# A change to a kernel

A Trainium2 kernel in raw Bass. Each change is traced through the code before it is run; then its result is given, and at the end why.

## The inputs

From the reference program:

~~~python
D_MODEL = 1024
BATCH = 1
SEQ = 256
DEPTH = 1
HG_HEADS = 8
HG_DK = 128
HG_DV = D_MODEL // HG_HEADS
HG_CHUNK = 32
NSA_HEADS = 8
NSA_GROUPS = 2
NSA_REP = NSA_HEADS // NSA_GROUPS
NSA_DK = 128
NSA_DV = 128
CMP_BLOCK = 32
CMP_STRIDE = 16
CMP_HIDDEN = 128
SLC_BLOCK = 64
SLC_TOPK = 16
WINDOW = 512
Q_BLOCK = 64
FORCE_SCORE = 1e4
REL_BUCKETS = 32
REL_MAX_DIST = 128
N_GROUPS = 4
EXP_PER_GROUP = 8
N_EXPERTS = N_GROUPS * EXP_PER_GROUP
TOPK_IN_GROUP = 2
D_EXPERT = D_MODEL // 2
MOE_BLOCK = 128
ALPHA = (2 * DEPTH) ** 0.25
BETA = (8 * DEPTH) ** -0.25
SPLITS = (HG_HEADS * HG_DK, HG_HEADS * HG_DK, HG_HEADS * HG_DV, HG_HEADS * HG_DV,
          NSA_HEADS * NSA_DK,
          NSA_GROUPS * NSA_DK, NSA_GROUPS * NSA_DV,
          NSA_GROUPS * NSA_DK, NSA_GROUPS * NSA_DV,
          NSA_GROUPS * NSA_DK, NSA_GROUPS * NSA_DV,
          3 * NSA_HEADS, D_MODEL, D_MODEL)
D_IN = sum(SPLITS)
N_MEM = 256
HEAD_DIM = 64
ATT_HEADS = 4
CONV_WIDTH = 384
def setup_inputs(seed=0):
    out = dict(first_inputs(seed))
    for name, value in second_inputs(seed + 1).items():
        if name != "x":
            out[name + "_2"] = value
    return out
def setup_inputs(seed=0):
    import zlib
    import numpy as np
    out = dict(_drawn_inputs(seed))
    spreads = {}
    factors = {'b_in': 4.49,
     'hg_lb_logits': 2.859,
     'hg_norm_w': 3.356,
     'cmp_pos_k': 8.0,
     'cmp_w1_k': 3.097,
     'cmp_b1_k': 64.0,
     'cmp_pos_v': 7.038,
     'cmp_b1_v': 8.0,
     'router_grp_b': 8.0,
     'router_exp_b': 3.375,
     'norm_mem_g_2': 8.0,
     'conv_b_2': 25.287,
     'conv_ln_b_2': 51.697,
     'k_k_2': 43.848,
     'lnx_g_2': 13.402,
     'lnx_b_2': 64.0,
     'conv_ln_g_2': 8.0,
     'k_a_2': 2.706,
     'norm_ffn_g_2': 6.839,
     'r_k_2': 2.795}
    for name, (base, spread) in spreads.items():
        noise = np.random.default_rng([zlib.crc32(name.encode()), seed]).standard_normal(out[name].shape)
        drawn = base * np.exp(spread * noise) if base else spread * noise
        out[name] = __import__('jax').numpy.asarray(drawn.astype(out[name].dtype))
    for name, factor in factors.items():
        out[name] = (out[name] * factor).astype(out[name].dtype)
    return out
~~~

## The kernel

This version passes the check below. Parts that the changes do not touch are left out, as marked.

~~~python
from contextlib import ExitStack
import numpy as np
import concourse.bass as bass
from concourse import mybir
F32 = mybir.dt.float32
ALU = mybir.AluOpType
ACT = mybir.ActivationFunctionType
AX = mybir.AxisListType
P = 128
D = 1024
KC = D // P
T = 256
TT = T // P
# ... lines 14 to 17 left out
BANKS = 8
# ... lines 19 to 27 left out
def pack(parts):
    cols, at = {}, 0
    for k, v in parts.items():
        cols[k] = (at, v.shape[1])
        at += v.shape[1]
    return cols, np.concatenate([v.astype(np.float32) for v in parts.values()], 1)
# ... lines 34 to 60 left out
def scan_masks():
    t = np.arange(P)
    i, j = (t % CHUNK)[:, None], np.arange(CHUNK)[None, :]
    parts = {"bone": t[:, None] // 64 == t[None, :] // 64, "slot": np.tile(np.arange(CAP), (P, 1)),
             "eye32": i == j, "eye64": (t % 64)[:, None] == np.arange(64)[None, :]}
    for d, late in enumerate((i < j, i > j)):
        parts[f"strictT{d}"] = late
        parts[f"uptoT{d}"] = late | (i == j)
        for m in MERGES:
            parts[f"mergeT{m}_{d}"] = -1.0 * ((i // (2 * m) == j // (2 * m)) & (i // m != j // m) & late)
    return pack(parts)
CST, CST_A = constants()
MSK, MSK_A = scan_masks()
UP0 = 4
VA = dict(b=0, mg=52, l0=68, l1=76, hgn=84, nmix=92, nmem=100, nffn=108)
VB = dict(mu0=0, mu1=12, w0=24, a0=30, kk=36, ka=39, rk=42, lxg=45, lxb=48, cb=51, cg=54, cbb=57, b1k=60, b1v=61)
VROWS = (116, 62, 93, 64)
N_VEC = 23
PLAN1 = [("mod", 1), ("hT", 4), ("modc", 1), ("cols", 4), ("rel", 1), ("q", 4), ("f", 4), ("v", 4), ("g", 4), ("nq", 4),
# ... lines 80 to 87 stand in the diff
SPREAD = ("v", "g", "kvs", "kvw")
PLAN2 = [("h3T", 4), ("in2", 6), ("in2b", 2), ("w0", 2), ("w1", 2), ("gg", 2), ("a0", 2), ("a1", 2),
         ("kks", 2), ("vt", 2), ("ca", 1), ("bon", 2), ("qa", 1), ("matt", 14),
         ("gn1", 2), ("y2", 4), ("gn2", 2), ("h4T", 8), ("scoreT", 1), ("aff", 1), ("affT", 1), ("rankT", 1)]
def build(nc, A, out):
    with ExitStack() as ctx:
        def sb(name, n):
            return ctx.enter_context(nc.sbuf_tensor(name, [P, n], F32))
        sems = {}
        def S(name):
            if name not in sems:
                sems[name] = ctx.enter_context(nc.semaphore(name))
            return sems[name]
# ... lines 101 to 113 left out
        ps = ctx.enter_context(nc.psum_tensor("ps", [P, BANKS * 512], F32))
# ... lines 115 to 120 left out
        def v3(ap, b):
            return ap.rearrange("p (b c) -> p b c", b=b)
# ... lines 123 to 134 left out
        def J(name, i=0):
            return plan[name] + i
        def bank(j, n=512, rows=P):
            return ps[0:rows, (j % BANKS) * 512:(j % BANKS) * 512 + n]
        full = [S(f"bank{b}_full") for b in range(BANKS)]
        free = [S(f"bank{b}_free") for b in range(BANKS)]
        def is_full(eng, j):
            eng.wait_ge(full[j % BANKS], j // BANKS + 1)
        def is_out(eng, j):
            eng.wait_ge(free[j % BANKS], j // BANKS + 1)
        def all_out(eng, name, n):
            for i in range(n):
                is_out(eng, J(name, i))
        def frees(ins, j):
            return ins.then_inc(free[j % BANKS], 1)
# ... lines 150 to 197 left out
        def last_job(n):
# ... lines 199 to 211 left out
            return J(*{"kvs": ("vs", 1), "kvw": ("vw", 1), "cw2": ("vcmp", 0), "mem": ("vm1", 0), "router": ("logitT", 0),
# ... lines 213 to 255 left out
        g1row, g2row = v3(arena(5)[:, 0:1024], 1), v3(brow[:, 0:1024], 1)
        lnr = v3(arena(1), 2)
        tmp = arena(4)[:, 0:512]
        h2 = v3(arena(8), TT)
# ... lines 260 to 265 left out
        modc2 = st[:, 0:16]
# ... lines 267 to 310 left out
        logitT = arena(4)[0:36, 0:256]
# ... lines 312 to 314 left out
        lg, oh4, el2, oh1, oh2, comb = (small(o, n) for o, n in ((0, 36), (72, 4), (80, 32), (144, 32), (208, 32), (272, 32)))
        rt_exp = small(336, 4)
        gmax, gkm, m1, m2, rt_d = (rt[:, 856 + 2 * i:858 + 2 * i] for i in range(5))
        combT = arena(4)[0:NE1, 0:256]
        chosen, ones1, place = (arena(6)[0:NE1, 256 * i:256 * i + 256] for i in range(3))
        rank1, most = v3(rt[:, 872:936], TT), rt[0:1, 936:937]
        onep1, gatep1 = v3(arena(7), TT), v3(arena(5), TT)
# ... lines 322 to 333 left out
        def is_compact(eng):
            eng.wait_ge(S("spread_ready"), 1)
# ... lines 336 to 339 left out
        memn, memT = v3(arena(3), TT), v3(arena(7), KC)
        xn2 = v3(arena(6), TT)
        kmT, vm = v3(vv[:, 0:512], 2), v3(vv[:, 512:1024], 2)
# ... lines 343 to 539 left out
        def _(pool):
# ... lines 541 to 609 left out
            def gather1(turn, at):
                late = not isinstance(turn, int)
                cols = bass.ds(turn * CAP1 + CAP1 * at, CAP1) if late else slice(CAP1 * at, CAP1 * at + CAP1)
# ... lines 613 to 618 left out
            with pool.If(fits > 0):
                pool.wait_ge(S("spread_ready"), 2)
# ... lines 621 to 648 left out
            all_out(pool, "a1", 2)
# ... lines 650 to 662 left out
            all_out(pool, "in2b", 2)
# ... lines 664 to 690 left out
            all_out(pool, "h4T", 8)
            load(fg[0], A["final_norm_g_2"][0, 0:512].partition_broadcast(P), "fg_loaded")
            pool.wait_ge(S("onehot_ready"), 2)
            with pool.Fori(0, NE2 // 4) as i:
                for j in range(4):
                    pool.wait_ge(S("turned2"), i * 4 + (j + 1))
                    for t in range(TT):
                        ins = nc.gpsimd.tensor_copy(gateR2[:, t], mid(gatep[:, t, bass.ds(i * 128 + 32 * j, 32)], 4))
# ... lines 699 to 701 left out
        def _(act):
# ... lines 703 to 711 left out
            def parts(j, dst, i):
                is_full(act, j)
                frees(nc.scalar.copy(dst[:, i // 2, (i % 2) * 512:(i % 2) * 512 + 512], bank(j)), j)
# ... lines 715 to 722 left out
            for i, r in enumerate(VROWS):
                is_full(act, J("cols", i))
                frees(nc.scalar.copy(colv[:, i * 128:i * 128 + r], bank(J("cols", i), r)), J("cols", i))
            all_out(act, "cols", 4)
            is_full(act, J("rel"))
            frees(nc.scalar.copy(relsb, bank(J("rel"), rows=HEADS)), J("rel"))
            act.wait_ge(S("lb_logit"), 1)
            nc.scalar.activation(lb, lb, ACT.Sigmoid).then_inc(S("lb_sigmoid"), 1)
            def pair(job, j, dst, func, stack_col):
                is_full(act, job)
                for i in range(2):
                    ins = nc.scalar.activation(dst[:, 2 * j + i, :], v3(bank(job), 2)[:, i, :], func,
                                               bias=col(0, stack_col + 2 * j + i))
                frees(ins, job)
# ... lines 737 to 761 left out
            for i in range(2):
# ... lines 763 to 765 left out
                frees(nc.scalar.copy(hpart[:, i, :], bank(J("part", i), P)), J("part", i))
# ... lines 767 to 771 left out
            frees(nc.scalar.copy(kcmp, bank(J("kcmp"), 30)), J("kcmp"))
            is_full(act, J("vcmp"))
            frees(nc.scalar.copy(vcmp, v3(bank(J("vcmp"), 256, NBLK), 2)), J("vcmp"))
            for j in range(4):
# ... lines 776 to 778 left out
                for t in range(TT):
                    ins = nc.scalar.copy(KT[:, t, 2 * j * P:(2 * j + 2) * P].rearrange("p (h n) -> p h n", h=2),
                                         v4(bank(J("KT", j)), 2, 2)[:, :, t, :])
                frees(ins, J("KT", j))
            for h in range(HEADS):
# ... lines 784 to 788 left out
                ins = nc.scalar.copy(O[:, :, h, :], v3(bank(jO(h), 256), TT))
# ... lines 790 to 809 left out
            def carry(h):
                j = jT(h, 0)
                is_full(act, j)
                nc.scalar.copy(arena(1)[:, (h % 2) * 1024:(h % 2) * 1024 + 256], bank(j, 256))
                frees(nc.scalar.copy(arena(1)[0:NBLK, (h % 2) * 1024 + 256:(h % 2) * 1024 + 512],
                                     ps[0:NBLK, (j % BANKS) * 512 + 256:(j % BANKS) * 512 + 512]), j)
                j = jT(h, 1)
                is_full(act, j)
                frees(nc.scalar.copy(arena(1)[:, (h % 2) * 1024 + 512:(h % 2) * 1024 + 1024], bank(j)), j)
                j = jT(h, 2)
                is_full(act, j)
                frees(nc.scalar.copy(ONT[:, h, :], bank(j, 256)), j)
# ... lines 822 to 828 left out
            for i in range(2):
                parts(J("g1b", i), g1row, i)
            for j in range(4):
                is_full(act, J("memT", j))
                for i in range(2):
                    ins = nc.scalar.activation(memT[:, 2 * j + i, :], v3(bank(J("memT", j)), 2)[:, i, :], ACT.Copy,
                                               scale=col(0, VA["nmem"] + 2 * j + i))
                frees(ins, J("memT", j))
            def memory_values(t):
# ... lines 838 to 846 stand in the diff
                for i in range(2):
                    k = 2 * j + i
# ... lines 849 to 865 stand in the diff
                    act.wait_ge(S("up_full"), turn * 4 + (4 * at + f + 1))
                    if not isinstance(turn, int) or at > 0:
                        act.wait_ge(S("hid_ready"), turn * 4 + (4 * (at - 1) + f + 1))
                    nc.scalar.activation(silu[:, f, :], ps[:, f * 512:f * 512 + 256], ACT.Silu)\
                        .then_inc(S("silu_ready"), 1)
            fits = is_compact(act)
            with act.If(fits > 0):
                for b in range(BANKS):
                    act.sem_inc(free[b], 2)
                def gathered(g):
                    act.wait_ge(S("comb1_full"), g)
                    for k in range(4):
                        ins = nc.scalar.activation(XE1[:, k, :], ps[:, 1024 + 128 * k:1152 + 128 * k], ACT.Identity,
                                                   bias=modc2[:, k:k + 1], scale=modc2[:, 8 + k:9 + k])
                    ins.then_inc(S("xe1_ready"), 1)
                def silu1(turn, at):
                    act.wait_ge(S("sum1_ready"), turn + (at + 1))
                    nc.scalar.activation(sg1, sum1[0:32], ACT.Silu).then_inc(S("silu1_ready"), 1)
                def turned_out(turn, at):
                    m = at % 2
                    act.wait_ge(S("turned1"), turn + (at + 1))
                    nc.scalar.copy(HT1, ps[:, m * 512:m * 512 + 512]).then_inc(S("hidT1_ready"), 1)
                gathered(1)
                silu1(0, 0)
                for at in range(3):
                    turned_out(0, at)
                    silu1(0, at + 1)
                with act.Fori(0, NE1 // 4 - 1) as i:
                    gathered(i + 2)
                    for at in range(4):
                        turned_out(i * 4, 3 + at)
                        silu1(i * 4, 4 + at)
                turned_out(0, NE1 - 1)
            with act.If(fits < 1):
                act.wait_ge(S("spread_ready"), 2)
                for i in range(16):
                    is_full(act, J("comb", i))
                    frees(nc.scalar.copy(WB[:, 2 * i:2 * i + 2, :], v3(bank(J("comb", i)), 2)), J("comb", i))
# ... lines 904 to 907 left out
            last_sums = ps[:, 3072:4096]
# ... lines 909 to 924 left out
            for j in range(6):
                is_full(act, J("in2", j))
                frees(nc.scalar.copy(PR[:, 2 * j:2 * j + 2, 1:257], v3(bank(J("in2", j)), 2)), J("in2", j))
# ... lines 928 to 932 left out
            nc.scalar.copy(CA[:, 2, :], b[0][:, 0, :])
# ... lines 934 to 936 left out
            def low_rank(name, dst, func, stack_col):
                for i in range(2):
                    j = J(name, i)
                    is_full(act, j)
                    for c in range(2 * i, min(3, 2 * i + 2)):
                        o = bank(j)[:, (c % 2) * 256:(c % 2) * 256 + 256]
                        if func is None:
                            ins = nc.scalar.copy(dst[:, c, :], o)
# ... lines 945 to 966 left out
            for t in range(TT):
                is_full(act, J("vt", t))
                frees(nc.scalar.copy(VTOK[:, t, :], bank(J("vt", t), 384)), J("vt", t))
# ... lines 970 to 972 left out
            frees(nc.scalar.copy(CA[:, 0:2, :], v3(bank(J("ca")), 2)), J("ca"))
            is_full(act, J("qa"))
            frees(nc.scalar.copy(qa, v3(bank(J("qa")), 2)), J("qa"))
# ... lines 976 to 982 left out
            def mcarry(h):
                is_full(act, jM(f"T{h}"))
                frees(nc.scalar.copy(mprobT(h), v3(bank(jM(f"T{h}")), TT)), jM(f"T{h}"))
            def mout(i):
                is_full(act, jM(f"O{i}"))
                frees(nc.scalar.copy(MIX[:, i, :], bank(jM(f"O{i}"), 256)), jM(f"O{i}"))
# ... lines 989 to 1007 left out
            for p, pair in enumerate(PAIRS):
                for d, t in pair:
                    act.wait_ge(S("tok_full"), 6 * p + 3 * d + 1)
                    nc.scalar.copy(RHS[d][:, :, 0:64], v3(dbank(d, 2, 0, 384), 6)).then_inc(S("tok_out"), 1)
                    for i, (b, dst) in enumerate(((3, PTOK), (0, KTOK))):
                        act.wait_ge(S("tok_full"), 6 * p + 3 * d + i + 2)
                        nc.scalar.copy(dst[d], dbank(d, b, 0, 384)).then_inc(S("tok_out"), 1)
                for d, t in pair:
                    act.wait_ge(S("rhs_full"), 6 * p + d + 1)
                    nc.scalar.copy(RHS[d][:, :, 64:128], v3(dbank(d, 0, 0, 384), 6)).then_inc(S("solve_out"), 1)
                for lev in range(4):
                    for d, t in pair:
                        act.wait_ge(S("lev_full"), 16 * p + 4 * lev + 2 + d + 1)
                        nc.scalar.copy(X[d], dbank(d, 3, 192, 192)).then_inc(S("x_out"), 1)
# ... lines 1022 to 1029 left out
                for s in range(NC4):
                    n = NC4 * p + s
                    for d, t in pair:
# ... lines 1033 to 1035 left out
                        nc.scalar.copy(HS[d][(n + 1) % 2], v3(dbank(d, chunk_at(d, s), 192, 192), 3))\
# ... lines 1037 to 1056 left out
            frees(nc.scalar.copy(scoreT, bank(J("scoreT"), T, NE2)), J("scoreT"))
# ... lines 1058 to 1060 left out
            frees(nc.scalar.copy(work, bank(J("affT"), T, NE2)), J("affT"))
            act.wait_ge(S("router_bias_loaded"), 48)
            with act.Fori(0, NE2 // 4) as i:
                act.wait_ge(S("xe_full"), i + 1)
                for k in range(4):
                    ins = nc.scalar.activation(XE[:, k, :], ps[:, 1024 + 128 * k:1152 + 128 * k], ACT.Copy,
                                               scale=nffn8[:, k:k + 1])
                ins.then_inc(S("xe_ready"), 1)
                for j in range(4):
                    act.wait_ge(S("up2_tiles"), i * 8 + (2 * j + 2 + UP0))
                    nc.scalar.activation(hid2, ps[0:64, (j % 2) * 512:(j % 2) * 512 + 512], ACT.Silu)\
                        .then_inc(S("silu2_ready"), 1)
                    act.wait_ge(S("turned2"), i * 4 + (j + 2))
                    nc.scalar.copy(HT2, ps[:, (j % 2) * 512:(j % 2) * 512 + 512]).then_inc(S("hidT_ready"), 1)
                    act.wait_ge(S("down2_tiles"), i * 8 + (2 * j + 2))
                    nc.scalar.copy(YE, ps[:, 1024:1536]).then_inc(S("ye_ready"), 1)
            act.wait_ge(S("sum1_done"), NE2)
            nc.scalar.activation(XE[:], v3(ps[:, 3072:4096], KC), ACT.Square, accum_out=mv[:, 1, 0:1])\
                .then_inc(S("squared"), 1)
        @block.tensor
        def _(pe):
            turn = [0]
            def job(name, i=0):
                return start(J(name, i))
            def start(j):
                assert j == turn[0], (j, turn[0], plan)
                turn[0] += 1
                if j >= BANKS:
                    pe.wait_ge(free[j % BANKS], j // BANKS)
                return j
            def fills(ins, j):
                ins.then_inc(full[j % BANKS], 1)
# ... lines 1093 to 1102 left out
            def mm(o, lhsT, rhs, start=True, stop=True):
                return nc.tensor.matmul(o, lhsT, rhs, start=start, stop=stop)
# ... lines 1105 to 1151 left out
            def mod_rows(name, i0):
                for i in range(2):
                    j = job(name, i)
                    fills(mm(bank(j), C("fold")[:, i0 + i:i0 + i + 1].to_broadcast([P, P]), mod2), j)
# ... lines 1156 to 1172 left out
            j = job("rel")
            fills(mm(bank(j, rows=HEADS), rel, onehot), j)
            all_out(pe, "hT", 4)
# ... lines 1176 to 1200 left out
            j = job("gate")
# ... lines 1202 to 1205 left out
            for i in range(2):
                n = tile("cw1")
                pe.wait_ge(S("blocks_ready"), i + 1)
                j = job("part", i)
                for p in range(32):
                    q = p % 4
                    ins = mm(bank(j, P)[32 * q:32 * q + 32, :], blocks[i][:, 30 * p:30 * p + 32],
                             slot(n, (32, 128))[:, p, :], p < 4, p >= 28)
                fills(ins, j)
            for i in range(2):
                is_out(pe, J("part", i))
                j = job("hid", i)
                fills(mm(bank(j, 30), hpart[:, i, :], C("fold")), j)
            n = tile("cw2")
            is_out(pe, J("hid", 0))
            j = job("kcmp")
            fills(mm(bank(j, 30), slot(n, (2, 128))[:, 0, :], h1[:, 0, :]), j)
            is_out(pe, J("hid", 1))
            j = job("vcmp")
            for g in range(2):
                ins = mm(bank(j, rows=NBLK)[:, g * P:(g + 1) * P], h1[:, 1, g * NBLK:(g + 1) * NBLK],
# ... lines 1227 to 1229 left out
            for jj in range(4):
                j = job("KT", jj)
# ... lines 1232 to 1236 left out
            for jj in range(4):
                j = job("att", jj)
                for c in range(2):
                    for t in range(TT):
                        h = 2 * jj + c
                        ins = mm(v4(bank(j), 2, 2)[:, c, t, :], KI[:, h, t * P:(t + 1) * P], Q[:, h, t * P:(t + 1) * P])
                fills(ins, j)
            def updates(h):
                pe.wait_ge(S("vm_ready"), 2 * (h + 1))
                if h == 0:
                    all_out(pe, "KT", 4)
                for t in range(TT):
                    j = start(jU(h, t))
                    fills(mm(bank(j), KT[:, t, h * P:(h + 1) * P], VM[:, h % 2, t].rearrange("p c v -> p (c v)")), j)
# ... lines 1251 to 1275 left out
            def scores(h):
                g = h // 4
                j = start(jS(h, 0))
                for t in range(TT):
                    ins = mm(bank(j)[:, NBLK * t:NBLK * t + NBLK], NQ[:, h, t * P:(t + 1) * P],
                             kcmp[:, g * NBLK:(g + 1) * NBLK])
                fills(ins, j)
                for t in range(TT):
                    j = start(jS(h, 1 + t))
                    n = P * (t + 1)
                    for i, k in enumerate((ks, kw)):
                        ins = mm(bank(j)[:, i * n:(i + 1) * n], NQ[:, h, t * P:(t + 1) * P], k[:, g, 0:n])
# ... lines 1288 to 1292 left out
            def weigh(h):
# ... lines 1294 to 1311 left out
                parts = [[(vs[0][0], probT(h, 0)), (vs[1][0], probT(h, 1)),
# ... lines 1313 to 1315 left out
                for t in range(TT):
                    for i, (a, b) in enumerate(parts[t]):
                        ins = mm(bank(j)[:, t * P:(t + 1) * P], a, b, i == 0, i == len(parts[t]) - 1)
                fills(ins, j)
            all_out(pe, "nq", 4)
# ... lines 1321 to 1324 left out
            all_out(pe, "vs", 2)
            all_out(pe, "vw", 2)
# ... lines 1327 to 1338 left out
            all_out(pe, "OHT", 4)
# ... lines 1340 to 1346 left out
            mod_rows("g1b", 0)
# ... lines 1348 to 1352 left out
                        n_out.append(tile("wout"))
                    ins, j = token_half("y", 2 * t + half, slot(n_out[half], (8, 512)), 0, 512, MT, t)
                    fills(ins, j)
            def logits(name, turned, wt, n, per=2):
                j = job(name)
                for k in range(KC):
                    if k % per == 0:
                        is_out(pe, J(turned, k // per))
                    ins = mm(bank(j, T, n), wt[:, k, :], hT[:, k, :], k == 0, k == KC - 1)
# ... lines 1362 to 1373 stand in the diff
                for k in range(k0, k1):
# ... lines 1375 to 1380 stand in the diff
                for k in range(KC):
                    o = (k % 2) * 256 + t * P
                    ins = nc.tensor.transpose(bank(js[k // 2])[:, o:o + P], h2[:, t, k::KC], ident)
# ... lines 1384 to 1412 stand in the diff
            with pe.If(fits > 0):
                for b in range(BANKS):
                    pe.sem_inc(full[b], 2)
            with pe.If(fits < 1):
                for i in range(16):
                    j = job("comb", i)
                    for k in range(2):
                        e = 2 * i + k
                        ins = mm(bank(j)[:, k * 256:k * 256 + 256], ident[0:NE1, e:e + 1].to_broadcast([NE1, P]), combT)
                    fills(ins, j)
                for b in range(4, 8):
                    is_out(pe, max(J("comb", i) for i in range(16) if J("comb", i) % BANKS == b))
                    nc.tensor.matmul(ps[:, b * 512:b * 512 + 512], zeros[:, 0:P], zeros, start=True,
                                     stop=True, skip_group_check=True)
            for b in range(BANKS):
                j = max(q for q in range(turn[0]) if q % BANKS == b)
                is_out(pe, j)
            def arrived1(turn, pos):
                if pos in (4, 5):
                    pe.wait_ge((down_loaded, up_loaded)[pos - 4][0], 16)
                else:
                    n = N1 + ring1(pos)
                    pe.wait_ge(loaded[n % RING], (0 if isinstance(turn, int) else turn * 8) + load_count(n))
            def up(turn, at, pos):
                a, b = tile_at1(pos, (8, 512)), tile_at1(pos + 1, (8, 512))
                late = not isinstance(turn, int)
                for m in (0, 1):
                    arrived1(turn, pos + m)
                for f in range(4):
                    if late or at > 0:
                        pe.wait_ge(S("hid_ready"), turn * 4 + (4 * (at - 1) + f + 1))
                    for half, wt in enumerate((a, b)):
                        for k in range(KC):
                            ins = mm(ps[:, f * 512 + half * 256:f * 512 + half * 256 + 256],
                                     wt[:, k, f::4], hT[:, k, :], k == 0, k == KC - 1)
                    ins.then_inc(S("up_full"), 1)
            def down(turn, at, pos):
                wt = tile_at1(pos, (4, 1024))
                arrived1(turn, pos)
                for f in range(4):
                    pe.wait_ge(S("hid_ready"), turn * 4 + (4 * at + f + 1))
                    for t in range(TT):
                        for half in range(2):
                            b = 4 + 2 * t + half
                            ins = nc.tensor.matmul(ps[:, b * 512:b * 512 + 512],
# ... lines 1458 to 1461 left out
            def up_compact(turn, at, pos):
# ... lines 1463 to 1466 left out
                for k in range(4):
                    for q in range(4):
                        kk = 4 * (q // 2) + k
                        ins = mm(ps[32 * q:32 * q + 32, (at % 2) * 512:(at % 2) * 512 + 512], XE1[:, kk, 32 * (at % 4):32 * (at % 4) + 32],
                                 wt[q % 2][:, kk, :], k == 0, k == 3)
                ins.then_inc(S("up_full"), 4)
            def down_compact(turn, at, pos):
                u = ps[:, (at % 2) * 512:(at % 2) * 512 + 512]
# ... lines 1475 to 1485 left out
                for i in range(2):
                    for half in range(2):
                        for two in range(2):
                            q, f = 2 * half + two, 2 * two + i
                            ins = mm(ps[32 * q:32 * q + 32, 1024:1536], HT1[:, 32 * f:32 * f + 32],
                                     wt[:, f, half * 512:half * 512 + 512], i == 0, i == 1)
                ins.then_inc(S("down1_full"), 1)
                pe.wait_ge(S("ye1_out"), turn + (at + 1))
                for t in range(TT):
                    for half in range(2):
                        b, r = 4 + 2 * t + half, slice(64 * half, 64 * half + 64)
# ... lines 1497 to 1511 stand in the diff
                pe.wait_ge(S("spread_ready"), 3)
                for b in range(4, 8):
                    nc.tensor.matmul(ps[:, b * 512:b * 512 + 512], alpha_eye,
                                     x[:, (b - 4) // 2, b % 2 * 512:b % 2 * 512 + 512], start=True,
                                     stop=True, skip_group_check=True)
                down_compact(0, 0, 4)
                up_compact(0, 2, 5)
                down_compact(0, 1, 7)
                up_compact(0, 3, 8)
                down_compact(0, 2, 10)
                with pe.Fori(0, NE1 // 4 - 1) as i:
                    gather(i + 1)
# ... lines 1524 to 1528 left out
            def all_experts():
# ... lines 1530 to 1541 left out
                pe.sem_inc(S("first_done"), NE1)
# ... lines 1543 to 1548 left out
            for i in range(3):
                n = tile("in2")
                for c in range(2):
                    products(job("in2", 2 * i + c), slot(n, (8, 512)), 256 * c, hT, "h3T" if i + c == 0 else None)
# ... lines 1553 to 1560 left out
            for name, m, rows, src in (("w0", 0, slice(0, 64), 9), ("w1", 0, slice(64, 128), 9), ("gg", 2, slice(0, P), 11),
                                       ("a0", 1, slice(0, 64), 10), ("a1", 1, slice(64, 128), 10)):
                for i in range(2):
                    j = job(name, i)
                    for c in range(2 * i, min(3, 2 * i + 2)):
                        ins = mm(bank(j)[:, (c % 2) * 256:(c % 2) * 256 + 256], up2[rows, m, c * P:(c + 1) * P],
# ... lines 1567 to 1569 left out
            def block_sums(name, src):
                for i in range(2):
                    j = job(name, i)
                    for c in range(2 * i, min(3, 2 * i + 2)):
                        ins = mm(bank(j)[:, (c % 2) * 256:(c % 2) * 256 + 256], msk("bone"), src[:, c, :])
# ... lines 1575 to 1577 left out
            for t in range(TT):
                j = job("vt", t)
# ... lines 1580 to 1584 left out
            products(job("ca"), slot(n, (8, 512)), 256, hT)
            pe.wait_ge(S("bonus_terms"), 4)
            block_sums("bon", BON)
            products(job("qa"), slot(n, (8, 512)), 0, hT)
            is_out(pe, J("km"))
            is_out(pe, J("vm0"))
            is_out(pe, J("vm1"))
            is_out(pe, J("qa"))
            def mscore(h):
                j = start(jM(f"S{h}"))
                r = slice(64 * (h % 2), 64 * (h % 2) + 64)
                for t in range(TT):
                    ins = mm(v3(bank(j), TT)[:, t, :], qa[r, h // 2, t * P:(t + 1) * P], kmT[r, h // 2, :])
# ... lines 1598 to 1605 left out
            def mweigh(i):
# ... lines 1607 to 1609 left out
                for h in (2 * i, 2 * i + 1):
                    for m in range(TT):
                        ins = mm(bank(j, 256)[64 * (h % 2):64 * (h % 2) + 64, :], vm[:, m, 64 * h:64 * h + 64],
                                 mprobT(h)[:, m, :], m == 0, m == TT - 1)
                fills(ins, j)
            def conv(c):
# ... lines 1616 to 1619 left out
                for s in range(8):
                    for q in range(4):
                        g = 4 * c + q
                        ins = mm(bank(j)[32 * q:32 * q + 32, (c % 2) * 256:(c % 2) * 256 + 256], taps[g > 4][:, 8 * g + s - (40 if g > 4 else 0), :],
# ... lines 1624 to 1627 left out
            def channel_sums(name, src):
                j = start(jM(name))
                for c in range(3):
                    ins = mm(bank(j, 256), ones_square, src[:, c, :], c == 0, c == 2)
# ... lines 1632 to 1647 left out
            prior = [max(q for q in range(turn[0]) if q % BANKS == b) for b in range(BANKS)]
# ... lines 1649 to 1661 left out
            def pair_products(p, d, i):
# ... lines 1663 to 1670 left out
                for pc in range(3):
                    for c in range(NC4):
                        tc = slice(32 * c, 32 * c + 32)
                        for par in range(2):
                            r = slice(64 * par, 64 * par + 64)
# ... lines 1676 to 1679 left out
            def bonus(p, d, t):
                pe.wait_ge(S("prod_out"), 8 * p + 2 + 2 * d + 2)
                for h in range(HEADS6):
                    for c in range(NC4):
                        tc = slice(32 * c, 32 * c + 32)
# ... lines 1685 to 1687 left out
            def merge_first(p, d, lev):
                pe.wait_ge(S("om_out"), lev * 2 + (14 * p + 4 + d + 1))
                pe.wait_ge(S("x_out"), lev * 2 + (10 * p + d + 1))
                pe.sem_inc(S("level_begun"), 1)
# ... lines 1692 to 1696 left out
            def merge_second(p, d, lev):
                pe.wait_ge(S("lev_out"), lev * 4 + (16 * p + d + 1))
                pe.sem_inc(S("level_begun"), 1)
# ... lines 1700 to 1839 left out
            pe.sem_inc(S("up2_tiles"), UP0)
            pe.sem_inc(S("turned2"), 1)
# ... lines 1842 to 1890 left out
        def _(dve):
# ... lines 1892 to 1935 left out
            def mod_columns(j, dst, shift, scale):
# ... lines 1937 to 1941 left out
                dve.sem_inc(S("modc_ready"), 1)
# ... lines 1943 to 1974 left out
            def rows_added(name, i, dst, row):
# ... lines 1976 to 1979 left out
                for t in range(TT):
# ... lines 1981 to 1984 left out
                    dve.sem_inc(S("bias_added"), 1)
# ... lines 1986 to 2003 left out
            all_out(dve, "q", 4)
# ... lines 2005 to 2015 left out
            for h in range(HEADS):
# ... lines 2017 to 2019 left out
                for t in range(TT):
# ... lines 2021 to 2035 left out
                    if t == 1:
                        dve.sem_inc(free[j % BANKS], 1)
# ... lines 2038 to 2098 left out
            for i in range(4):
                j = J("br", 4 + i)
                is_full(dve, j)
                c = slice(2 * i, 2 * i + 2)
# ... lines 2103 to 2121 left out
            all_out(dve, "g1b", 2)
            def residual(j, gate, t, half, src):
                c = slice(half * 512, half * 512 + 512)
# ... lines 2125 to 2131 left out
            for t in range(TT):
# ... lines 2133 to 2144 left out
                ts(h2[:, t, :], x[:, t, :], mv[:, t, 0:1], rstd[:, t:t + 1], ALU.subtract, ALU.mult)\
                    .then_inc(S("h2_ready"), 1)
            m = v3(bank(J("modc2"), 16), KC)
            mod_columns(J("modc2"), [modc2[:, 0:8], modc2[:, 8:16]], m[:, :, 0], m[:, :, 1])
            modulated("h2T", modc2)
            say(nc.vector.memset(zeros, 0.0), "zeros_ready")
            j = J("route")
# ... lines 2152 to 2182 left out
            say(tt(comb, oh1, oh2, ALU.add), "comb_ready")
            is_out(dve, J("combT"))
            nc.vector.memset(ones1, 1.0)
            link(ts(chosen, combT, 0.0, None, ALU.is_gt))
            link(nc.vector.tensor_tensor_scan(place, ones1, chosen, 0.0, ALU.mult, ALU.add))
            link(tt(chosen, chosen, place, ALU.mult))
            say(ts(chosen, chosen, -1.0, None, ALU.add), "place_ready")
            j = J("rankT1")
            is_full(dve, j)
# ... lines 2192 to 2197 stand in the diff
            for t in range(TT):
                ins = tt(v3(onep1[:, t, P:], NE1 - 4), last(rank1[:, t, 4:], CAP1), mid(C("ekey"), NE1 - 4),
                         ALU.is_equal)
            link(ins)
            for t in range(TT):
                ins = tt(v3(gatep1[:, t, :], NE1), v3(onep1[:, t, :], NE1), last(comb[:, t, :], CAP1), ALU.mult)
            say(ins, "spread_ready")
            fits = dve.value_load(compact[0:1, 0:1], min_val=0, max_val=1)
            all_out(dve, "comb", 16)
            def hidden(turn, at):
                late = not isinstance(turn, int)
                wb = WB[:, turn + at, :]
                for f in range(4):
# ... lines 2211 to 2215 left out
                    tt(hid[:, f, :], hid[:, f, :], ps[:, f * 512 + 256:f * 512 + 512], ALU.mult)\
                        .then_inc(S("hid_ready"), 1)
            with dve.If(fits > 0):
                def gathered(g):
                    dve.wait_ge(S("comb1_full"), g)
                    for k in range(4, 8):
                        ins = ts(XE1[:, k, :], ps[:, 1024 + 128 * k:1152 + 128 * k], modc2[:, 8 + k:9 + k],
                                 modc2[:, k:k + 1], ALU.mult, ALU.add)
                    ins.then_inc(S("xe1_ready"), 1)
                def hidden1(turn, at):
                    u = ps[:, (at % 2) * 512:(at % 2) * 512 + 512]
# ... lines 2227 to 2232 left out
                def gained(turn, at):
                    dve.wait_ge(S("down1_full"), turn + (at + 1))
                    tt(YE1, ps[:, 1024:1536], gain1, ALU.mult).then_inc(S("ye1_out"), 1)
                gathered(1)
                all_out(dve, "g2b", 2)
                ts(alpha_eye, ident, ALPHA, None, ALU.mult)
                for half in range(2):
                    r = slice(64 * half, 64 * half + 64)
                    ins = ts(gain1[r], g2row[r, 0, 512 * half:512 * half + 512], 1.0, None, ALU.add)
                ins.then_inc(S("spread_ready"), 1)
                dve.wait_ge(S("spread_ready"), 3)
# ... lines 2244 to 2253 left out
            with dve.If(fits < 1):
# ... lines 2255 to 2260 left out
                for t in range(TT):
                    for half in range(2):
                        b, c = 4 + 2 * t + half, slice(half * 512, half * 512 + 512)
                        bk = ps[:, b * 512:b * 512 + 512]
                        stt(tmp, g2row[:, 0, c], 1.0, bk, ALU.add, ALU.mult).then_inc(S("general_done"), 1)
# ... lines 2266 to 2268 left out
            summed = v3(ps[:, 2048:4096], TT)
# ... lines 2270 to 2333 left out
            for i in range(2):
# ... lines 2335 to 2339 left out
                dve.sem_inc(S("kk_sums"), 1)
            def prepare(p, d, part):
                t = dict(PAIRS[p])[d]
                tk = slice(t * P, (t + 1) * P)
# ... lines 2344 to 2379 left out
            all_out(dve, "w0", 2)
            prepare(0, 0, 0)
            all_out(dve, "w1", 2)
# ... lines 2383 to 2412 left out
            for p, pair in enumerate(PAIRS):
                for d, t in pair:
                    dve.wait_ge(S("prod_full"), 4 * p + d + 1)
                    masked(ATM, d, slice(1, 3), 0, "strictT").then_inc(S("prod_out"), 1)
                for d, t in pair:
                    dve.wait_ge(S("prod_full"), 4 * p + 2 + d + 1)
                    masked(BT, d, slice(0, 4, 3), 0, "strictT").then_inc(S("prod_out"), 1)
                    masked(KR, d, slice(0, 4, 3), 96, "uptoT").then_inc(S("prod_out"), 1)
# ... lines 2421 to 2423 left out
                for d, t in pair:
                    masked(PR_, d, slice(1, 3), 96, "uptoT").then_inc(S("prod_out"), 1)
# ... lines 2426 to 2466 left out
            dve.sem_inc(S("y_done"), 1)
# ... lines 2468 to 2520 left out
            with dve.Fori(0, NE2 // 4) as i:
                dve.wait_ge(S("xe_full"), i + 1)
                tt(XE[:, 4:8, :], v3(ps[:, 1536:2048], 4), last(nffn8[:, 4:8], P), ALU.mult).then_inc(S("xe_ready"), 1)
                for j in range(4):
                    dve.wait_ge(S("silu2_ready"), i * 4 + (j + 1))
                    tt(hid2, hid2, ps[64:128, (j % 2) * 512:(j % 2) * 512 + 512], ALU.mult).then_inc(S("hid2_ready"), 1)
# ... lines 2527 to 2568 left out
~~~

## The check

Each version is built for the chip and then run in the instruction-level simulator with its race detector on. The run must end, and the outputs must be finite and agree with the reference within bounds. A version can fail by a data race, a semaphore race, a deadlock, NaN or inf, wrong values, a read of memory that it has not written, or a refusal by the build. The simulator fills memory that was never written with NaN and refuses most reads of bytes that still belong to an earlier tile.

## Change 1, to the kernel above

~~~diff
--- before.py
+++ after.py
@@ -80,8 +80,8 @@
          ("kvc", 2), ("ks", 1), ("vs", 2), ("kw", 1), ("vw", 2), ("gate", 1), ("part", 2), ("hid", 2), ("kcmp", 1), ("vcmp", 1),
          ("KT", 4), ("att", 4), ("head", 3 * HEADS), ("mg0", 2), ("OHT", 4),
          ("nsa", 6 * HEADS + 14), ("br", 8),
-         ("g1b", 2), ("y", 4), ("memT", 4), ("g2b", 2), ("modc2", 1),
-         ("h2T", 4), ("vm0", 1), ("logitT", 1), ("route", 1), ("km", 1), ("vm1", 1), ("combT", 1), ("rankT1", 1), ("comb", 16)]
+         ("g1b", 2), ("y", 4), ("memT", 4), ("modc2", 1), ("vm0", 1),
+         ("h2T", 4), ("vm1", 1), ("logitT", 1), ("route", 1), ("km", 1), ("combT", 1), ("g2b", 2), ("rankT1", 1), ("comb", 16)]
 IN2 = (2, 3, 4, 0, 1)
 ADA_BEFORE = ((0, 1, 2), (), (), (), (), (), (4, 5), ())
 ADA_WITHIN = ((3,), (), (), (), (), (), (6,), (7,))
@@ -838,9 +838,7 @@
                 j = J(f"vm{t}")
                 is_full(act, j)
                 frees(nc.scalar.copy(vm[:, t, :], bank(j, 256)), j)
-            is_full(act, J("modc2"))
-            for i in range(2):
-                parts(J("g2b", i), g2row, i)
+            memory_values(0)
             act.wait_ge(S("modc_ready"), 2)
             for j in (0, 2):
                 is_full(act, J("h2T", j))
@@ -849,17 +847,20 @@
                     ins = nc.scalar.activation(hT[:, k, :], v3(bank(J("h2T", j)), 2)[:, i, :], ACT.Identity,
                                                bias=modc2[:, k:k + 1], scale=modc2[:, 8 + k:9 + k])
                 frees(ins, J("h2T", j))
-            memory_values(0)
             is_full(act, J("logitT"))
             frees(nc.scalar.copy(logitT, bank(J("logitT"), T, 36)), J("logitT"))
             act.wait_ge(S("route_step"), 1)
             nc.scalar.activation(rt_exp, rt_exp, ACT.Exp).then_inc(S("route_exp"), 1)
-            is_full(act, J("km"))
-            frees(nc.scalar.copy(kmT, v3(bank(J("km")), 2)), J("km"))
             act.wait_ge(S("route_step"), 2)
             nc.scalar.activation(rt_d, rt_d, ACT.Exp).then_inc(S("route_exp"), 1)
             is_full(act, J("combT"))
             frees(nc.scalar.copy(combT, bank(J("combT"), T, NE1)), J("combT"))
+            is_full(act, J("km"))
+            frees(nc.scalar.copy(kmT, v3(bank(J("km")), 2)), J("km"))
+            is_full(act, J("modc2"))
+            is_full(act, J("g2b", 1))
+            for i in range(2):
+                parts(J("g2b", i), g2row, i)
             memory_values(1)
             def silus(turn, at):
                 for f in range(4):
@@ -1362,12 +1363,12 @@
                 fills(ins, j)
             pe.wait_ge(S("mem_normed"), 2)
             transposes("memT", memn)
-            mod_rows("g2b", 6)
             j = job("modc2")
             for k in range(KC):
                 for half in range(2):
                     ins = mm(bank(j)[64 * half:64 * half + 64, 2 * k:2 * k + 2], mod2[:, k::KC], C("fold")[:, 2 + half:6:2])
             fills(ins, j)
+            all_out(pe, "memT", 4)
             n_mem = tile("mem")
             mem_tile = slot(n_mem, (16, 256))
             def memory_values(j, t, k0, k1):
@@ -1375,6 +1376,7 @@
                     ins = mm(bank(j, 256), memT[:, k, t * P:(t + 1) * P], mem_tile[:, 8 + k, :], k == 0, k == KC - 1)
                 if k1 == KC:
                     fills(ins, j)
+            memory_values(job("vm0"), 0, 0, KC)
             js = [job("h2T", j) for j in range(4)]
             for t in range(TT):
                 pe.wait_ge(S("h2_ready"), t + 1)
@@ -1384,29 +1386,41 @@
                     if t == TT - 1 and k % 2 == 1:
                         fills(ins, js[k // 2])
                 if t == 0:
-                    all_out(pe, "memT", 4)
-                    memory_values(job("vm0"), 0, 0, KC)
+                    j_vm = job("vm1")
+                memory_values(j_vm, 1, 2 * t, 2 * t + 2)
             n = tile("router")
             logits("logitT", "h2T", slot(n, (8, 36)), 36)
+            memory_values(j_vm, 1, 4, 5)
             is_out(pe, J("logitT"))
             j = job("route")
             for t in range(TT):
                 ins = nc.tensor.transpose(bank(j)[:, 36 * t:36 * t + 36], logitT[:, t * P:(t + 1) * P], ident[0:36, 0:36])
             fills(ins, j)
             chunk_pair("km", 0, mem_tile, 0, memT)
-            j_vm = job("vm1")
-            memory_values(j_vm, 1, 0, 5)
             pe.wait_ge(S("comb_ready"), 1)
             j = job("combT")
             for t in range(TT):
                 ins = nc.tensor.transpose(bank(j, rows=NE1)[:, t * P:(t + 1) * P], comb[:, t, :], ident)
             fills(ins, j)
-            memory_values(j_vm, 1, 5, KC)
+            mod_rows("g2b", 6)
+            memory_values(j_vm, 1, 5, 6)
             pe.wait_ge(S("place_ready"), 1)
             j = job("rankT1")
             for t in range(TT):
                 nc.tensor.transpose(bank(j)[:, NE1 * t:NE1 * t + NE1], chosen[:, t * P:(t + 1) * P], ident[0:NE1, 0:NE1])
             fills(nc.tensor.transpose(bank(j, rows=1)[:, 64:64 + NE1], place[:, T - 1:T], ident[0:NE1, 0:NE1]), j)
+            memory_values(j_vm, 1, 6, KC)
+            def gather(g):
+                cols = slice(0, P) if isinstance(g, int) else bass.ds(g * P, P)
+                for k in range(KC):
+                    for t in range(TT):
+                        ins = mm(ps[:, 1024 + 128 * k:1152 + 128 * k], h2[:, t, k::KC], onep1[:, t, cols], t == 0,
+                                 t == TT - 1)
+                ins.then_inc(S("comb1_full"), 1)
+            is_out(pe, J("vm1"))
+            is_out(pe, J("logitT"))
+            pe.wait_ge(S("spread_ready"), 1)
+            gather(0)
             pe.wait_ge(S("zeros_ready"), 1)
             fits = is_compact(pe)
             is_out(pe, J("combT"))
@@ -1497,15 +1511,7 @@
                         ins = nc.tensor.matmul(ps[:, b * 512:b * 512 + 512], HT1[r, 256 + t * P:256 + (t + 1) * P],
                                                YE1[r, :], start=False, stop=True, skip_group_check=True)
                     ins.then_inc(S(("first_done", "down_done")[t]), 1)
-            def gather(g):
-                cols = slice(0, P) if isinstance(g, int) else bass.ds(g * P, P)
-                for k in range(KC):
-                    for t in range(TT):
-                        ins = mm(ps[:, 1024 + 128 * k:1152 + 128 * k], h2[:, t, k::KC], onep1[:, t, cols], t == 0,
-                                 t == TT - 1)
-                ins.then_inc(S("comb1_full"), 1)
             def compact_experts():
-                gather(0)
                 pe.wait_ge(S("xe1_ready"), 2)
                 up_compact(0, 0, 0)
                 up_compact(0, 1, 2)
@@ -2192,6 +2198,7 @@
             link(nc.vector.tensor_reduce(most, bank(j, rows=1)[:, 64:64 + NE1], AX.X, ALU.max))
             ts(compact[0:1, 0:1], most, float(CAP1), None, ALU.is_le)
             carried(ts(rank1, v3(bank(j, 64), TT), -1.0, float(NE1), ALU.mult, ALU.add), j)
+            is_full(dve, J("vm1"))
             for t in range(TT):
                 ins = tt(v3(onep1[:, t, 0:P], 4), last(rank1[:, t, 0:4], CAP1), mid(C("ekey"), 4), ALU.is_equal)
             say(ins, "spread_ready")
~~~

### Trace

1. The diff, hunk by hunk.
 - PLAN1: order becomes modc2, vm0, h2T(4), vm1, logitT, route, km, combT, g2b(2), rankT1, comb(16). The total is unchanged.
 - ACT: `memory_values(0)` moves ahead of h2T. km is copied after combT. g2b is copied after `is_full` on modc2 and on g2b 1. vm1 is last.
 - PE: g2b rows move behind combT, `all_out(pe, "memT", 4)` and vm0 move ahead of h2T, and vm1 is split into 0:2, 2:4, 4:5, 5:6, 6:8.
 - PE: `gather` is defined earlier, and `gather(0)` runs before `is_compact`, writing ps[:, 1024:2048] (banks 2, 3).
 - `compact_experts` loses its `gather(0)`.
 - DVE: `is_full(dve, J("vm1"))` is added before the first onep1 write.

2. Job numbers, with HEADS = 8. mod 0, hT 1-4, modc 5, cols 6-9, rel 10, q 11-14, f 15-18, v 19-22, g 23-26, nq 27-30, kvc 31-32, ks 33, vs 34-35, kw 36, vw 37-38, gate 39, part 40-41, hid 42-43, kcmp 44, vcmp 45, KT 46-49, att 50-53, head 54-77, mg0 78-79, OHT 80-83, nsa 84-145, br 146-153, g1b 154-155, y 156-159, memT 160-163. New part: modc2 164 (bank 4), vm0 165 (5), h2T 166-169 (6, 7, 0, 1), vm1 170 (2), logitT 171 (3), route 172 (4), km 173 (5), combT 174 (6), g2b 175-176 (7, 0), rankT1 177 (1), comb 178-193.

3. Does `assert j == turn[0]` hold? PE calls job for modc2, vm0, four h2T, then vm1 inside t == 0, then logitT, route, km in `chunk_pair`, combT, g2b 0 and 1, rankT1. That is 164 to 177 in plan order, so the assert holds.

4. Does each start find its bank free?
 - modc2 to h2T 1 (banks 4-7): the last two of 164-167 need y 158, 159 out; the first two need y 156, 157. DVE `residual` handles y.
 - h2T 2, 3, vm1 and logitT need memT 160-163 out, copied by ACT before `memory_values(0)`.
 - route needs modc2 out (DVE `mod_columns`, ahead of routing). km needs vm0 out, now early on ACT.
 - combT needs h2T 0 (ACT), g2b 0 needs h2T 1 (DVE), g2b 1 needs h2T 2 (ACT), rankT1 needs h2T 3 (DVE). All precede the point on their engines.

5. Is there a cycle in ACT's new order? ACT: memT, vm0, h2T 0/2, logitT, exp, exp, combT, km, modc2, g2b, vm1. PE fills vm0 before h2T and needs memT out and the mem tile. combT needs `comb_ready`, which needs both exps; these no longer sit around km, and km is already filled by PE. g2b is filled before PE waits on `place_ready`. DVE gets there through `is_out(dve, J("combT"))`, ahead of ACT's g2b. vm1's last piece comes after rankT1, and only then does PE wait on `is_out` vm1. DVE's new wait needs that last piece, which needs `place_ready`, already said. No cycle.

6. vm1 as an open group. Pieces k = 0,1 / 2,3 / 4 / 5 / 6,7 cover 0..7 once; k == 0 starts, k == 7 stops, `fills` fires at k1 == KC. Other starts in the interval go to banks 6, 7, 0, 1, 3, 4, 5, 6, 7, 0, 1. The Trainium skill on PSUM says a first matmul clears bits only in its own 2 KiB bank, so bank 2's partial sum survives.

7. Is memT overwritten while still read? `memT` and `onep1` both are arena(7). The old order had vm1 finish before rankT1, whose full count DVE awaited. Now k = 6, 7 follow rankT1. The added `is_full(dve, J("vm1"))` waits full[2] >= 22, attached to the last matmul. km's reads are earlier on PE, and the skill's TensorE page states matmuls complete in program order. The write to onep1 follows that wait.

8. The early gather in banks 2 and 3. `is_out(pe, J("vm1"))` waits free[2] >= 22, and `is_out(pe, J("logitT"))` waits free[3] >= 22. These are exactly the last users of those banks before comb. Width is 8 x 128 = 1024 columns, k 0..3 in bank 2 and 4..7 in bank 3. Each k group finishes both t before the next starts.

9. Inputs of the gather. It reads onep1[:, t, 0:128], written by the op that says spread_ready 1; PE waits for 1. The concurrent DVE write is `onep1[:, t, P:]`, disjoint. h2 was covered by `h2_ready` 2, and when fits is 1 the read only moves earlier, so an overwriter safe before stays later.

10. When fits is 0, the gather result goes unused. comb 178 on bank 2 starts with free[2] >= 22, on the same PE, and overwrites it. comb1_full is waited on only in the fits > 0 code. When fits is 1, ACT and DVE `gathered(1)` wait for 1, and `gather(i + 1)` meets `gathered(i + 2)`: counts unchanged.

11. Semaphore totals. free[0] has jobs 0..176 = 23, plus 2 = 25, the need of job 192. Other banks follow: two comb jobs each. ACT's `sem_inc(free[b], 2)` comes after spread_ready 1, after DVE's frees of route and rankT1 and after ACT's own g2b, km and vm1. PE's `sem_inc(full[b], 2)` comes after vm1 and logitT are out. No wait is met early.

12. g2row sits in brow. If mod2 shared it, g2b's late copy would threaten the PE reads; the storage of mod2 is left out. ACT waits `is_full` modc2 and `is_full(act, J("g2b", 1))` before either part, and both PE matmuls precede that count. The reader `all_out(dve, "g2b", 2)` precedes gain1; some of the general branch's lines are left out, though `all_out(dve, "comb", 16)` puts DVE behind ACT's later work there. Other writers of mod2 between modc2 and combT are not printed.

13. vm and kmT are in vv, and vm0 is now written slightly earlier, after a PE job following every y matmul. A late non-PE reader of vv is not printed. The mem tile's last job is `("vm1", 0)`, still its last reader, km being earlier on PE.

14. Weighing: order, banks, counts and the memT/onep1 overlap all close. The riskiest new access is the onep1 write over memT, closed by `is_full(dve, J("vm1"))`; next is the early gather, closed by the two `is_out` lines. The remaining risk is the unseen lifetime of mod2. The forecast is that the version will pass.

Verdict before the run: it passes the check (chance of passing: 84 in 100).

### Result

The version failed with a semaphore race.

~~~text
SemaphoreRace: Activation (I-1159) increments semaphore 110:bank2_free from 22 to 24 and is not ordered after PE (I-3230)'s wait for it >= 22, which can be met by Activation (I-1144) (incremented it to 22) and also by this update: on hardware the wait may pass after either.
~~~

## Trying a fix

Step 11 compared totals and placed ACT's `sem_inc(free[b], 2)` after ACT's own vm1 copy. Program order alone does not order that sequencer increment after the copy's completion increment. I-1159 takes bank2_free from 22 to 24. PE's I-3230 waits for 22, the count of `is_out(pe, J("vm1"))`: vm1 is job 170, bank 2, 170 // 8 + 1 = 22. I-1144, the copy, should supply it. The change made vm1 the last copy and added that wait outside the branch; `spread_ready` follows only `is_full(dve, J("vm1"))`. ACT has to wait for its own copy before the increments. That leaves the early gather alone. `all_out(dve, "g2b", 2)` needs, for jobs 175 and 176, free[7] >= 22 and free[0] >= 23; no printed wait orders those copies before the increments, but the printed `all_out(dve, "comb", 16)` ahead of it already counts both. The logitT wait is safe through PE, route and DVE.

~~~diff
--- before.py
+++ after.py
@@ -872,4 +872,6 @@
             fits = is_compact(act)
             with act.If(fits > 0):
+                all_out(act, "g2b", 2)
+                is_out(act, J("vm1"))
                 for b in range(BANKS):
                     act.sem_inc(free[b], 2)
~~~

ACT now observes free[7] >= 22, free[0] >= 23 and free[2] >= 22 before adding 2 to any bank, so each addition is ordered after the increments that the PE and DVE waits count. The three waits are met by copies already issued on ACT, so they add no cycle, and totals stay unchanged. A second fault behind the first, likely in the storage of `mod2` or `brow` that is left out, is the remaining risk; passing is likely. Chance of passing: 87 in 100.

The patched version passed the check.

The run bears out the vm1 wait as a cure; the patched version was not run on a chip. The early gather stays, and totals are unchanged. The three waits were run only together. The g2b waits may be more order than needed. In the cause, "The change made vm1 the last copy" is false: `memory_values(1)` already followed combT in ACT's code, and the change moved km and g2b.

## Why change 1 failed

An increment that a wait for at least a count did not count is safe when it is ordered after the wait, or after the increments that the wait counted; the +2 was ordered after neither. The patch supplies the second order.

Before the change, vm1 was job 175 in bank 7, and PE had no wait for it before `is_compact`. The g2b jobs were 164 and 165, and PE had to see them out before logitT (172) and route (173) could start, which put both copies before `spread_ready`. The new plan took that protection away.

For a chip: the Trainium skill's PSUM page says a sequencer-only increment does not wait for earlier engine work to complete. The page counts semaphore operations in that class, so 21 + 2 = 23 could release PE while ACT still reads bank 2, and the gather would collide with the copy. If the copy always completes first, the early pass is harmless. Not run, so unclear.

The trace in hindsight. Step 11 went wrong: "comes after spread_ready 1, after DVE's frees of route and rankT1 and after ACT's own g2b, km and vm1 ... No wait is met early." It took ACT's issue order as completion order. Step 8 had written down free[2] >= 22, and step 11 named the `sem_inc`; the two were never paired.

The printed code showed it: DVE's new line waits for vm1 full, not out, and ACT had no wait on its own copy before the +2. In the earlier kernel PE's closing `is_out(pe, j)` for bank 2 takes job 186 and wants 24, which on the `fits > 0` path only the +2 completes, so it counted that increment. The logitT wait differs, since PE had already waited for logitT before route. Step 14 called the early gather closed by the two `is_out` lines; for vm1 that held only once the +2 was ordered too, as it is in the patched version.

To carry over. When a change adds a wait on a counter, or reorders the jobs that such a wait counts, and another engine raises that counter in bulk to make up for skipped jobs, check that the bulk increment is ordered after the wait, or after the completed increments that the wait counts, not merely that the totals agree.
